# A change to a kernel

A Trainium2 kernel in Tile. Each change is traced through the code before it is run; then its result is given, and at the end why.

## The inputs

From the reference program:

~~~python
D_MODEL = 1024
BATCH = 1
SEQ = 512
DEPTH = 2
PLE_DIM = 256
EPS = 1e-6
MLA_HEADS = 4
MLA_Q_RANK = 384
MLA_KV_RANK = 256
MLA_NOPE = 128
MLA_ROPE = 64
MLA_V = 128
MLA_WIDTH = MLA_HEADS * MLA_V
ROPE_THETA = 10000.0
Q_BLOCK = 128
GLA_HEADS = 4
GLA_DK = 64
GLA_DV = 128
GLA_WIDTH = GLA_HEADS * GLA_DV
GLA_GATE_RANK = 16
GLA_TAU = 16.0
GLA_CHUNK = 64
D_MIX = MLA_WIDTH + GLA_WIDTH
IN_SPLITS = (
    MLA_Q_RANK,
    MLA_KV_RANK,
    MLA_ROPE,
    MLA_WIDTH,
    GLA_HEADS * GLA_DK,
    GLA_HEADS * GLA_DK,
    GLA_WIDTH,
    GLA_GATE_RANK,
    GLA_GATE_RANK,
    GLA_WIDTH,
)
D_IN = sum(IN_SPLITS)
HEAD_DIM = 64
N_ATTN_HEADS = 8
ATTN_WIDTH = N_ATTN_HEADS * HEAD_DIM
DILATED_PATTERNS = ((128, 1), (512, 4), (2048, 16))
NEG_INF = -1e30
N_DELTA_HEADS = 4
DELTA_DK = 128
DELTA_DV = 128
DELTA_K_WIDTH = N_DELTA_HEADS * DELTA_DK
DELTA_V_WIDTH = N_DELTA_HEADS * DELTA_DV
DELTA_CONV = 4
DELTA_CHUNK = 64
MIX_WIDTH = ATTN_WIDTH + DELTA_V_WIDTH
D_FF = 2816
def setup_inputs(seed=0):
    out = dict(first_inputs(seed))
    for name, value in second_inputs(seed + 1).items():
        if name != "x":
            out[name + "_2"] = value
    return out
def setup_inputs(seed=0):
    import zlib
    import numpy as np
    out = dict(_drawn_inputs(seed))
    spreads = {}
    factors = {'mla_q_norm': 8.0, 'mla_kv_norm': 8.0, 'ple_norm': 5.507, 'ffn_conv_b_2': 4.492}
    for name, (base, spread) in spreads.items():
        noise = np.random.default_rng([zlib.crc32(name.encode()), seed]).standard_normal(out[name].shape)
        drawn = base * np.exp(spread * noise) if base else spread * noise
        out[name] = __import__('jax').numpy.asarray(drawn.astype(out[name].dtype))
    for name, factor in factors.items():
        out[name] = (out[name] * factor).astype(out[name].dtype)
    return out
~~~

## The kernel

This version passes the check below. Parts that the changes do not touch are left out, as marked.

~~~python
from contextlib import ExitStack
import numpy as np
import concourse.bass as bass
import concourse.tile as tile
from concourse import mybir
F32 = mybir.dt.float32
F32R = mybir.dt.float32r
I32 = mybir.dt.int32
AF = mybir.ActivationFunctionType
ALU = mybir.AluOpType
AX = mybir.AxisListType
PSUM = bass.MemoryType.PSUM
DRAM = bass.MemoryType.DRAM
P = 128
SEQ = 512
NT = SEQ // P
D = 1024
KT = D // P
EPS = 1e-6
LAYERS = 2
D_FF = 2816
NPAIR = D_FF // P
NEG = -1e30
WR, WH, NRT = 2, 4, 4
# ... lines 25 to 29 left out
W_TOTAL = LAYERS * sum(W1_SIZES)
def shape_consts():
    r = np.arange(P)
    same = (r[:, None] // 64) == (r[None, :] // 64)
# ... lines 34 to 58 left out
    at, o = {}, 0
    for n, v in cst2.items():
        at[n] = (o, v.shape[1])
# ... lines 62 to 75 left out
N_GAIN = 13
# ... lines 77 to 80 left out
def body(ctx, tc, a, out, plan, n1=LAYERS, n2=LAYERS, dbg=None):
# ... lines 82 to 84 left out
    def pool(name, stack, bufs=1, **kw):
        return stack.enter_context(tc.tile_pool(name=name, bufs=bufs, reuse_waits="tile", **kw))
    acts = pool("acts", ctx)
    wts = pool("wts", ctx)
    ops = pool("ops", ctx)
    base = pool("base", ctx)
    wraw = pool("wraw", ctx)
    sml = pool("sml", ctx, bufs=4)
    wk = pool("wk", ctx, bufs=2)
    dr = ctx.enter_context(tc.tile_pool(name="dr", bufs=2, space=DRAM))
    psum = ctx.enter_context(tc.tile_pool(name="psum", bufs=1, space=PSUM))
    banks, turn = {}, {}
    def deal(**roles):
        banks.clear()
        banks.update(roles)
    def bank(role):
        b = banks[role]
        i = turn[role] = (turn.get(role, -1) + 1) % len(b)
        return psum.tile([P, 512], F32, tag=f"b{b[i]}", name=f"ps_{role}")
    deal(mm=(0, 1, 2, 3), tr=(4, 5, 6, 7))
    ident = base.tile([P, P], F32, name="ident")
    powm = base.tile([P, 4], F32, name="powm")
    nc.gpsimd.memset(powm, -0.5)
    ones = base.tile([P, 4], F32, name="ones")
# ... lines 109 to 111 left out
    def take(n, pick):
        o = off[0]
        off[0] += P * n
        plan.append((n, pick))
        with tc.high_priority(offset=lead[0]):
            raw = wraw.tile([P, 1024], F32, tag="wr", name="wr", bufs=WR)
            nc.sync.dma_start(raw[:, :n], a["w"][o:o + P * n].rearrange("(p n) -> p n", p=P))
            hi = wts.tile([P, 1024], F32R, tag="wh", name="wh", bufs=WH)
            lo = wts.tile([P, 1024], F32R, tag="wl", name="wl", bufs=WH)
            nc.scalar.copy(hi[:, :n], raw[:, :n])
            nc.vector.tensor_tensor(lo[:, :n], raw[:, :n], hi[:, :n].bitcast(F32), ALU.subtract)
        return hi, lo
    def take_n(name, l, cols, kts):
        c = len(cols)
        g = max(1, 1024 // c)
        res = []
        for i in range(0, len(kts), g):
            ks = kts[i:i + g]
            def pick(I, ks=ks):
                w = I[name][l][:, cols]
                return np.concatenate([w[k * P:(k + 1) * P] for k in ks], 1)
            hi, lo = take(c * len(ks), pick)
            for j in range(len(ks)):
                res.append((hi[:, j * c:(j + 1) * c], lo[:, j * c:(j + 1) * c]))
        return res
    def take_t(name, l, colsets, kt):
        def pick(I):
            w = I[name][l]
            return np.concatenate(
                [w[k * P:(k + 1) * P][:, c] for c in colsets for k in range(kt)], 1)
        hi, lo = take(P * kt * len(colsets), pick)
        res = []
        for i in range(len(colsets)):
            res.append([(hi[:, (i * kt + k) * P:(i * kt + k + 1) * P],
                         lo[:, (i * kt + k) * P:(i * kt + k + 1) * P]) for k in range(kt)])
        return res
    def mm3(ps, l, r, start, stop):
        nc.tensor.matmul(ps, l[0], r[0], start=start, stop=False)
        nc.tensor.matmul(ps, l[0], r[1], start=False, stop=False)
        nc.tensor.matmul(ps, l[1], r[0], start=False, stop=stop)
    def cut(pair, sl):
        return pair[0][:, sl], pair[1][:, sl]
    def tsl(t, n=P):
        return slice(t * n, (t + 1) * n)
    def v4(ap):
        return ap.rearrange("p (t c) -> p t c", t=NT)
    def mid(ap, n):
        return ap.unsqueeze(1).to_broadcast([ap.shape[0], n, ap.shape[1]])
    def end(ap, n):
        return ap.unsqueeze(2).to_broadcast([P, ap.shape[1], n])
    late = []
    def flush():
        with tc.high_priority(offset=0):
            while late:
                late.pop(0)()
    steps = []
    def later(n, fn):
        steps.append([n, fn])
    def tick():
        for s in steps:
            s[0] -= 1
        while True:
            due = [s for s in steps if s[0] <= 0]
            if not due:
                return
            steps.remove(due[0])
            due[0][1]()
    def settle():
        while steps:
            tick()
    def n_out(w, xk, c, evac, k_outer=False, then={}):
        nk = len(w)
        if k_outer:
            pss = [bank("mm") for _ in range(NT)]
            for k in range(nk):
                for t in range(NT):
                    mm3(pss[t][:, :c], cut(xk[k], tsl(t)), w[k], k == 0, k == nk - 1)
            for t in range(NT):
                evac(t, pss[t])
            return
        for t in range(NT):
            ps = bank("mm")
            for k in range(nk):
                mm3(ps[:, :c], cut(xk[k], tsl(t)), w[k], k == 0, k == nk - 1)
                tick()
            if late:
                late.pop(0)()
            evac(t, ps)
            if t in then:
                then[t]()
    def t_out(w, xk, evac):
        nk = len(w)
        ps = bank("mm")
        for k in range(nk):
            mm3(ps, w[k], xk[k], k == 0, k == nk - 1)
            tick()
        flush()
        evac(ps)
# ... lines 210 to 222 left out
    def t_out_halves(ws, xk):
        pss = [bank("mm") for _ in ws]
        for hf in range(2):
            sl = slice(hf * 256, hf * 256 + 256)
            for w, ps in zip(ws, pss):
                for k in range(len(w)):
                    mm3(ps[:, sl], w[k], cut(xk[k], sl), k == 0, k == len(w) - 1)
                flush()
        return pss
    def split(src, hi, lo):
        nc.scalar.copy(hi, src)
        nc.vector.tensor_tensor(lo, src, hi.bitcast(F32), ALU.subtract)
    def split_scaled(src, s, hi, lo):
        nc.scalar.activation(hi, src, AF.Copy, scale=s)
        nc.vector.scalar_tensor_tensor(lo, src, s, hi.bitcast(F32), ALU.mult, ALU.subtract)
    def flip(src, n=NT, role="tr", w=P):
        ps = bank(role)
        for j in range(n):
            nc.tensor.transpose(ps[:w, tsl(j)], src[:, tsl(j, w)], ident)
        return ps
    def rstd(ss, w, inv_n, pl=sml, bufs=4):
        r = pl.tile([P, 4], F32, tag="rstd", name="rstd", bufs=bufs)
        nc.gpsimd.tensor_scalar(r[:, :w], ss, inv_n, EPS, ALU.mult, ALU.add)
        r2 = sml.tile([P, 4], F32, tag="rstd2", name="rstd2")
        nc.gpsimd.tensor_tensor(r2[:, :w], r[:, :w], powm[:, :w], ALU.pow)
        return r2
    def sumsq(src, junk):
        ss = sml.tile([P, 1], F32, tag="ss", name="ss")
        nc.scalar.activation(junk, src, AF.Square, accum_out=ss)
        return ss
    H0, H1 = slice(0, 512), slice(512, 1024)
    def rstd2(halves, junk):
        ss = sml.tile([P, 2], F32, tag="ss2", name="ss2")
        r = sml.tile([P, 2], F32, tag="r2h", name="r2h")
        for i in range(2):
            nc.scalar.activation(junk[i], halves[i], AF.Square, accum_out=ss[:, i:i + 1])
            nc.gpsimd.tensor_scalar(r[:, i:i + 1], ss[:, i:i + 1], 1.0 / D, r[:, 0:1] if i else EPS, ALU.mult, ALU.add)
        r2 = sml.tile([P, 1], F32, tag="r2o", name="r2o")
        nc.gpsimd.tensor_tensor(r2, r[:, 1:2], powm[:, :1], ALU.pow)
        return r2
    def load_x(pl, src):
        x = pl.tile([P, NT, D], F32, name="x")
        for t in range(NT):
            nc.sync.dma_start(x[:, t], src[:, t])
        return x
    def gain_row(pl, i):
        g = pl.tile([P, D], F32, tag="gain", name="gain", bufs=2)
        nc.sync.dma_start(g, a["gain"][i:i + 1, :].partition_broadcast(P))
        return g
    def act_tiles():
        xh = [acts.tile([P, 4, SEQ], F32R, tag="xh", name="xh", bufs=2) for _ in range(2)]
        xl = [acts.tile([P, 4, SEQ], F32R, tag="xl", name="xl", bufs=2) for _ in range(2)]
        return xh, xl
    def op_tile(i, name, dt_=F32R):
        return ops.tile([P, 4, SEQ], dt_, tag=f"op{i}", name=name, bufs=2)
    def op_tiles():
        return [op_tile(0, "x2h") for _ in range(2)], [op_tile(1, "x2l") for _ in range(2)]
    def klist(xt):
        xh, xl = xt
        return [(xh[k // 4][:, k % 4], xl[k // 4][:, k % 4]) for k in range(KT)]
    def norm_t(halves, gain, t, xt, pl=wk, bufs=2, r=None):
        xn = [pl.tile([P, 512], F32, tag="xn", name="xn", bufs=bufs) for _ in range(2)]
        if r is None:
            r = rstd2(halves, xn)
        for h, sl in enumerate((H0, H1)):
            nc.vector.scalar_tensor_tensor(xn[h], halves[h], r, gain[:, sl], ALU.mult, ALU.mult)
        def flips():
            for h in range(2):
                ps = flip(xn[h])
                split(v4(ps), xt[0][h][:, :, tsl(t)], xt[1][h][:, :, tsl(t)])
        late.append(flips)
    def two(ap):
        return [ap[:, H0], ap[:, H1]]
    def tmp(n=512):
        return wk.tile([P, 512], F32, tag="th", name="th")[:, :n]
    def rope(src, cs, sn, dst):
        H = src.shape[1]
        t2 = tmp(H * 64).rearrange("p (h d) -> p h d", h=H)
        nc.vector.tensor_tensor(dst, src, mid(cs, H), ALU.mult)
        sv = src.rearrange("p h (s d) -> p h s d", s=2)
        for s in range(2):
            nc.vector.tensor_tensor(t2[:, :, tsl(s, 32)], sv[:, :, 1 - s], mid(sn[:, tsl(s, 32)], H), ALU.mult)
        nc.vector.tensor_tensor(dst, dst, t2, ALU.add)
    def silu2(src, dst, n):
        th = tmp(n)
        nc.scalar.activation(th, src, AF.Tanh, scale=0.5)
        nc.vector.scalar_tensor_tensor(dst, th, 1.0, src, ALU.add, ALU.mult)
    def heads(ap, h=4):
        return ap.rearrange("p (h d) -> p h d", h=h)
    def block1():
        with ExitStack() as c1:
            b1 = pool("b1", c1)
            CS = b1.tile([P, NT, 64], F32, name="CS")
            SN = b1.tile([P, NT, 64], F32, name="SN")
            cst1 = b1.tile([P, 96 + SEQ], F32, name="cst1")
            inv1, scan, diag2 = cst1[:, 0:32], cst1[:, 32:32 + SEQ], cst1[:, 32 + SEQ:96 + SEQ]
            icst1 = b1.tile([P, P], I32, name="icst1")
            amask = [b1.tile([P, NT, P], F32, name=f"amask{i}") for i in range(2)]
            xt = act_tiles()
            with ExitStack() as c0:
                p0 = pool("p0", c0)
                x = p0.tile([P, NT, D], F32, name="x")
# ... lines 325 to 327 left out
                xj = p0.tile([P, D], F32, name="xj")
                def norm0(t):
                    norm_t(two(x[:, t]), g, t, xt, p0, 2, rstd(sumsq(x[:, t], xj), 1, 1.0 / D, p0, 1)[:, 0:1])
# ... lines 331 to 343 left out
                posi = p0.tile([P, NT], I32, name="posi")
                nc.sync.dma_start(posi, a["pos"])
                posf = p0.tile([P, NT], F32, name="posf")
                nc.vector.tensor_copy(posf, posi)
                ang = p0.tile([P, NT, 32], F32, name="ang")
                kk = p0.tile([P, NT, 32], F32, name="kk")
                ki = p0.tile([P, NT, 32], I32, name="ki")
# ... lines 351 to 375 left out
    def rng1(i):
        return np.arange(o1[i], o1[i + 1])
    def first_w(l, kts=range(KT), before=()):
        return [*before, *take_n("w_in", l, np.concatenate([rng1(i) for i in (1, 2, 7, 8)]), kts)]
    def layer1(l, xt, xd, CS, SN, cst, pss):
# ... lines 381 to 383 left out
        with ExitStack() as cl:
# ... lines 385 to 387 left out
            par = pl.tile([P, 4], F32, name="par")
# ... lines 389 to 391 left out
            def gt(tag, n):
                return pc.tile([P, SEQ], F32, tag=tag, name=tag, bufs=n)
            def pair4(i, name):
                return [op_tile(i, name) for _ in range(2)]
            def pairs(hl):
                return [(hl[0][:, k], hl[1][:, k]) for k in range(4)]
            qn = pair4(0, "qn")
            cqh, cql = pair4(1, "cq")
            qr = pl.tile([P, 4, SEQ], F32R, name="qr")
            kr = [pl.tile([P, SEQ], F32R, name=f"kr{i}") for i in range(2)]
            early = pl.tile([P, 2048], F32, tag="vmh", name="early", bufs=1)
# ... lines 403 to 406 left out
            lgr = pl.tile([P, 1024], F32R, name="lgr")
# ... lines 408 to 410 left out
            gqk = pl.tile([P, 4, SEQ], F32, tag="gqk", name="gqk", bufs=1)
            gq, gk = (gqk[:, 0], gqk[:, 1]), (gqk[:, 2], gqk[:, 3])
            gv = pc.tile([P, NT, 512], F32, name="gv")
            sgg = pc.tile([P, NT, 512], F32, name="sgg")
            sga = pl.tile([P, 4, SEQ], F32, name="sga")
            F, B = slice(0, 64), slice(64, 128)
            yt = []
            nbias = pl.tile([P, 4], F32, name="nbias")
# ... lines 419 to 436 left out
            def gla_scale(h):
                b = gs[h]["b"]
                bv = b.rearrange("p (n c) -> p n c", c=64)
                ref = sml.tile([P, 3, 8], F32, tag="ref", name="ref", bufs=2)
# ... lines 441 to 446 left out
                dec = sml.tile([P, 8], F32, tag="dec", name="dec", bufs=3)
# ... lines 448 to 463 left out
            def gla_scores(h):
# ... lines 465 to 469 left out
                A = amask[h % 2]
# ... lines 471 to 478 left out
            def gla_state(h):
# ... lines 480 to 485 left out
                S = pc.tile([P, 8, P], F32, tag="S", name="S", bufs=1)
# ... lines 487 to 497 left out
            def gla_own(h):
                gs[h]["o"] = o = bank("og")
                for t in range(NT):
                    nc.tensor.matmul(o[:, tsl(t)], gs[h]["A"][:, t], gv[:, t, tsl(h)], start=t == 0, stop=False)
            def gla_past(h):
                o, qe, S = (gs[h][n] for n in ("o", "qe", "S"))
                for n in range(8):
                    nc.tensor.matmul(o[tsl(n % 2, 64), tsl(n // 2)], qe[:, tsl(n, 64)], S[:, n],
                                     start=False, stop=n >= 6)
            def gla_norm(h):
                o = gs[h]["o"]
                y = gt("y", 1)
                ss = sml.tile([P, 4], F32, tag="ss4", name="ss4")
                for t in range(NT):
                    nc.scalar.activation(y[:, tsl(t)], o[:, tsl(t)], AF.Square, accum_out=ss[:, t:t + 1])
                r = rstd(ss, 4, 1.0 / P)
                for t in range(NT):
                    nc.scalar.activation(y[:, tsl(t)], o[:, tsl(t)], AF.Copy, scale=r[:, t:t + 1])
                nc.vector.tensor_tensor(sgg[:, :, tsl(h)], v4(y), sgg[:, :, tsl(h)], ALU.mult)
            def gla_out(h):
                ps = bank("og")
                for t in range(NT):
                    nc.tensor.transpose(ps[:, tsl(t)], sgg[:, t, tsl(h)], ident)
                split(ps, yt[0][1][:, h], yt[1][1][:, h])
            ckh = pc.tile([P, 2, SEQ], F32R, name="ckh")
            ckl = pc.tile([P, 2, SEQ], F32R, name="ckl")
            def normed(ps, n, gain):
                x = tmp(n)
                r = rstd(sumsq(ps[:, :n], x), 1, 1.0 / n)
                nc.vector.scalar_tensor_tensor(x, ps[:, :n], r[:, 0:1], gain, ALU.mult, ALU.mult)
                return x
            def ev_q(t, ps):
                x = normed(ps, 384, q_gain)
                def flips():
                    pt = flip(x, 3)
                    split(heads(pt[:, :384], 3), cqh[:, 0:3, tsl(t)], cql[:, 0:3, tsl(t)])
                late.append(flips)
            def ev_kv(t, ps):
                x = normed(ps, 256, kv_gain)
                rp = sml.tile([P, 160], F32, tag="rp", name="rp", bufs=1)
# ... lines 538 to 556 left out
            def ev_gg(t, ps):
                silu2(ps, sgg[:, t], 512)
                nc.vector.scalar_tensor_tensor(heads(sgg[:, t]), heads(sgg[:, t]), 0.5, mid(o_gain, 4),
                                               ALU.mult, ALU.mult)
            def do_gqk(j):
                for dst, i, s in ((gq, 4, 0.125), (gk, 5, 1.0)):
                    w, = take_t("w_in", l, [rng(i)[tsl(j)]], KT)
                    t_out(w, xk, lambda ps, d=dst[j], s=s: nc.scalar.activation(d, ps, AF.Copy, scale=s))
            def do_ga(h):
                w, = take_t("w_in", l, [rng(3)[tsl(h)]], KT)
                t_out(w, xk, lambda ps: silu2(ps, sga[:, h], 512))
# ... lines 568 to 571 left out
            def do_qn(hp):
                ws = take_t("w_uq", l, [nope(2 * hp), nope(2 * hp + 1)], 3)
                for i, w in enumerate(ws):
                    t_out(w, cq, lambda ps, h=2 * hp + i: split_scaled(ps, qs, qn[0][:, h], qn[1][:, h]))
            def ev_qr(t, ps):
                both = tmp()
                src, rq = both[:, 0:256], both[:, 256:512]
                nc.scalar.activation(src, ps[:, :256], AF.Copy, scale=qs)
                rope(heads(src), CS[:, t], SN[:, t], heads(rq))
                pt = flip(rq, 4, w=64)
                nc.scalar.copy(qr[F, :, tsl(t)], v4(pt[F]))
                nc.vector.tensor_tensor(qr[B, :, tsl(t)], v4(pt[F]), qr[F, :, tsl(t)].bitcast(F32), ALU.subtract)
            kn = []
            def do_kn():
                kn.extend(pair4(1, "kn"))
                ws = take_t("w_ukv", l, [np.arange(h * 256, h * 256 + P) for h in range(4)], 2)
                for h, w in enumerate(ws):
                    t_out(w, ck, lambda ps, h=h: split(ps, kn[0][:, h], kn[1][:, h]))
            vm = []
            def do_vm():
                vm.append(pl.tile([P, NT, 512], F32R, tag="vmh", name="vmh", bufs=1))
                vm.append(pl.tile([P, NT, 512], F32R, tag="gqk", name="vml", bufs=1))
                n_out(take_n("w_ukv", l, np.concatenate([np.arange(h * 256 + P, h * 256 + 256) for h in range(4)]),
                             range(2)), ck, 512, lambda t, ps: split_scaled(ps, 0.5, vm[0][:, t], vm[1][:, t]))
# ... lines 596 to 636 left out
            def scores(h, hf):
                es = []
                for i in range(2):
# ... lines 640 to 644 left out
                    mx = sml.tile([P, 1], F32, tag="mx", name="mx")
                    nc.vector.tensor_reduce(mx, s, AX.X, ALU.max, negate=True)
                    e = pa.tile([P, 512], F32, tag="e", name="e", bufs=EB)
                    ls = sml.tile([P, 1], F32, tag="ls", name="ls")
# ... lines 649 to 653 left out
            def weigh(es):
                ph = pa.tile([P, NT, 256], F32R, tag="ph", name="ph", bufs=PB)
                pl_ = pa.tile([P, NT, 256], F32R, tag="pl", name="pl", bufs=PB)
                for b in range(2):
                    ps = bank("pt")
                    for j in range(2):
                        for i in range(2):
                            nc.tensor.transpose(ps[:, tsl(2 * j + i)], es[i][:, tsl(2 * b + j)], ident)
                    split(heads(ps, 2), ph[:, 2 * b:2 * b + 2], pl_[:, 2 * b:2 * b + 2])
                return ph, pl_
            def values(h, hf, pp):
                sl = slice(hf * 256, hf * 256 + 256)
                o = bank("o")[:, :256]
                for j in range(NT):
                    mm3(o, (vm[0][:, j, tsl(h)], vm[1][:, j, tsl(h)]), (pp[0][:, j], pp[1][:, j]), j == 0, j == NT - 1)
                y = pa.tile([P, 256], F32, tag="y", name="y", bufs=2)
                nc.vector.tensor_tensor(y, o, sga[:, h, sl], ALU.mult)
                split(y, yt[0][0][:, h, sl], yt[1][0][:, h, sl])
# ... lines 672 to 683 left out
        with ExitStack() as co:
# ... lines 685 to 692 left out
                def ev(t, ps, c=c):
                    xs = x[:, t, c * 512:c * 512 + 512]
                    nc.vector.tensor_tensor(xs, ps, xs, ALU.add)
                    if c == 1:
                        with tc.high_priority(offset=0):
                            norm_t(two(x[:, t]), g, t, x2)
# ... lines 699 to 701 left out
            pj = [po.tile([P, NT, 512], F32, name=f"pj{c}") for c in range(2)]
# ... lines 703 to 709 left out
            xn = dr.tile([P, NT, D], F32, tag="xd", name="xd")
            for c in range(2):
                w = take_n("w_ple_gate", l, np.arange(c * 512, c * 512 + 512), range(KT))
                def ev(t, ps, c=c):
# ... lines 714 to 718 left out
                    if c == 1:
                        with tc.high_priority(offset=150):
                            if last:
                                xn_ = [po.tile([P, 512], F32, tag="xn", name="xn", bufs=4) for _ in range(2)]
# ... lines 723 to 732 left out
    def rng2(i):
        return np.arange(o2[i], o2[i + 1])
    def z_w(l, j):
        two_ = [rng2(i)[2 * j:2 * j + 2] for i in (7, 8)]
        return take_n("w_in_2", l, np.concatenate([rng2(6)[j * 256:j * 256 + 256], *two_]), range(KT))
    def block2(xt, xd, pss):
        with ExitStack() as c2:
            b2 = pool("b2", c2)
            def rt():
                return b2.tile([P, SEQ], F32, tag="rt", name="rt", bufs=NRT)
            par = []
            row = []
            for l in range(LAYERS):
                p_ = b2.tile([P, PAR2], F32, name=f"par2_{l}")
                nc.sync.dma_start(p_, a["par2"][l])
                par.append(p_)
                r_ = b2.tile([P, ROW2], F32, name=f"row2_{l}")
                nc.sync.dma_start(r_, a["row2"][l:l + 1, :].partition_broadcast(P))
                row.append(r_)
            dA = [dr.tile([P, 4, 256], F32, name=f"dA{l}", bufs=1) for l in range(LAYERS)]
            dT = [[dr.tile([P, 4, 256], F32, name=f"dT{l}{i}", bufs=1) for i in range(2)] for l in range(LAYERS)]
            zt = tmp()
            nc.gpsimd.memset(zt, 0.0)
            for l in range(n2):
# ... lines 757 to 763 left out
    def mix2(l, rt, xt, par, row, dA, dT, pss):
# ... lines 765 to 767 left out
        with ExitStack() as cm:
            pm = pool(f"pm{l}", cm)
            deal(mm=(0, 1, 2), tr=(3,), d=(4, 5, 6, 7), pv=(4,), qv=(5,), dS=(6, 7), po=(3,),
                 s=(0, 1, 4), pt=(2, 5), o=(3,), mo=(6, 7))
            cst2 = pm.tile([P, CONSTS["cst2"].shape[1]], F32, name="cst2")
            nc.sync.dma_start(cst2, a["cst2"])
            def cc(n):
                return cst2[:, CST2[n][0]:CST2[n][0] + CST2[n][1]]
            def gt(tag, n):
                return pm.tile([P, SEQ], F32, tag=tag, name=tag, bufs=n)
            def dt():
                return gt("dt", 8)
            def s16(nm):
                return pm.tile([P, 4, NT], F32, name=nm)
            def f16(ap):
                return ap.rearrange("p h t -> p (h t)")
            F, B = slice(0, 64), slice(64, 128)
            HF = (F, B)
            def b64(ap):
                return ap.rearrange("p (n c) -> p n c", c=64)
            d_gain, a_log, dt_b = row[:, 0:128], row[:, 128:132], row[:, 132:136]
            half_w = pm.tile([P, 48], F32, name="half_w")
# ... lines 790 to 793 left out
            for j in range(2):
                def ev(t, ps, j=j):
                    zs, th = z[t][:, tsl(j, 256)], tmp(256)
                    hs = slice(2 * j, 2 * j + 2)
                    silu2(ps[:, :256], th if j else zs, 256)
# ... lines 799 to 817 left out
            nc.vector.tensor_scalar(beta, beta, 0.5, 0.5, ALU.mult, ALU.add)
            nc.vector.tensor_tensor(aa, aa, end(dt_b, NT), ALU.add)
            nc.scalar.activation(e1, aa, AF.Abs)
            nc.scalar.activation(e1, e1, AF.Exp, scale=-1.0)
# ... lines 822 to 824 left out
            ea = pm.tile([P, 4], F32, name="ea")
            nc.scalar.activation(ea, a_log, AF.Exp)
            nc.vector.tensor_scalar(ea, ea, -1.0, None, ALU.mult)
            nc.vector.tensor_tensor(graw, sp, end(ea, NT), ALU.mult)
            ngraw = s16("ngraw")
            nc.vector.tensor_scalar(ngraw, graw, -1.0, None, ALU.mult)
            decl = pm.tile([P, 4, NT, 2], F32, name="decl")
            kd, eg = s16("kd"), s16("eg")
            def decays():
                ps = bank("d")
                nc.tensor.matmul(ps[:, 0:16], cc("tri"), f16(graw), start=True, stop=True)
                nc.tensor.matmul(ps[:, 16:32], cc("same"), f16(graw), start=True, stop=True)
# ... lines 837 to 840 left out
                        nc.tensor.matmul(pd[:, hs, :, u ^ g], cc("same")[:, 64 * u:64 * u + 1].to_broadcast([P, P]),
                                         graw[:, hs], start=True, stop=True)
                nc.vector.tensor_copy(f16(eg), ps[:, 0:16])
                nc.vector.tensor_tensor(f16(kd), ps[:, 16:32], f16(eg), ALU.subtract)
                nc.scalar.activation(kd, kd, AF.Exp)
                nc.scalar.activation(eg, eg, AF.Exp)
                nc.scalar.activation(decl, pd, AF.Exp)
            later(6, decays)
            ordered = cm.enter_context(ExitStack())
            ordered.enter_context(tc.manual_schedule(engines={mybir.EngineType.PE}))
            def conv_silu(m, ps, dst):
                with tc.high_priority(offset=0):
                    conv_silu_(m, ps, dst)
            def chunks(ap):
                return ap.rearrange("p (t u c) -> p t u c", t=NT, u=2)
            def conv_silu_(m, ps, dst):
                acc = gt("cv", 5)
                nc.scalar.activation(acc, ps, AF.Copy, scale=half_w[:, 4 * m + 3:4 * m + 4])
                for j in range(1, 4):
                    nc.vector.scalar_tensor_tensor(acc[:, j:], ps[:, :SEQ - j], half_w[:, 4 * m + 3 - j:4 * m + 4 - j],
                                                   acc[:, j:], ALU.mult, ALU.add)
                th = tmp()
                nc.scalar.activation(th, acc, AF.Tanh)
                if m % 4 < 2:
                    nc.vector.scalar_tensor_tensor(dst, th, 1.0, acc, ALU.add, ALU.mult)
                else:
                    for u in range(2):
                        nc.vector.scalar_tensor_tensor(chunks(dst)[:, :, 1 - u], chunks(th)[:, :, u], 1.0,
                                                       chunks(acc)[:, :, u], ALU.add, ALU.mult)
            def dn(m, dst):
                w, = take_t("w_in_2", l, [o_[3] + np.arange(m * P, m * P + P)], KT)
                t_out(w, xk, lambda ps: conv_silu(m, ps, dst))
            low = {"A": 0, "qT": 0, "ET": 1, "kN": 1}
            def set4(tag, dt_=F32):
                if tag in low:
                    return op_tile(low[tag], tag, dt_)
                return pm.tile([P, 4, SEQ], dt_, tag=tag, name=tag, bufs=1)
            def rows(ap):
                return [ap[:, i] for i in range(4)]
            wT_, ET_, kN, qT = set4("A"), set4("ET"), rows(set4("kN")), rows(set4("qT"))
            nc.gpsimd.memset(ET_, 0.0)
            kT = rows(set4("kT"))
            EA = set4("lo")
            E, A = EA[:, 0:2], EA[:, 2:4]
            ssk, ssq = s16("ssk"), s16("ssq")
            sv, sa, sk = s16("sv"), s16("sa"), s16("sk")
            cq, cq2 = s16("cq"), s16("cq2")
            def k_rows(h):
                nc.scalar.copy(kN[h], flip(kT[h]))
                sq = tmp()
                for t in range(NT):
                    nc.scalar.activation(sq[:, tsl(t)], kN[h][:, tsl(t)], AF.Square, accum_out=ssk[:, h, t:t + 1])
                rk = rstd(ssk[:, h], 4, 1.0)
                nc.vector.tensor_tensor(sv[:, h], beta[:, h], rk[:, :4], ALU.mult)
                nc.vector.tensor_tensor(sa[:, h], sv[:, h], rk[:, :4], ALU.mult)
                nc.vector.tensor_tensor(sk[:, h], sa[:, h], eg[:, h], ALU.mult)
            def k_heads():
                for h in range(4):
                    dn(4 + h, kT[h])
                    later(10, lambda h=h: k_rows(h))
                    if h % 2:
                        later(2 if h == 1 else 1, lambda g=h // 2: log_decays(g))
                        later(11, lambda g=h // 2: k_scores(g))
            tri = cc("tri")
            dk = [None, None]
            def log_decays(g):
                M = bank("d")
# ... lines 908 to 918 left out
            def k_scores(g):
                G, d = bank("d"), dk[g]
                for i in range(8):
                    for p in HF:
                        kc = chunks(kT[2 * g + i // NT])[:, i % NT, HF.index(p)]
                        nc.tensor.matmul(G[p, tsl(i, 64)], kc, kc, start=True, stop=True)
                nc.vector.tensor_tensor(d, d, G, ALU.mult)
                nc.vector.tensor_tensor(b64(A[:, g]), b64(d), end(f16(sa[:, 2 * g:2 * g + 2]), 64), ALU.mult)
                nc.sync.dma_start(dA[:, 2 * g:2 * g + 2], A[:, g].rearrange("p (h c) -> p h c", h=2))
                if g:
                    invert()
            def diag(d, u):
                row_ = 4 * 256
                return bass.AP(d.tensor, d.offset + 16 * (u * row_ + u % 4), [[64, 16], [row_, 16], [1, 16]])
            def invert():
                LR = dt().rearrange("p (b r c) -> p b r c", b=2, r=16)
# ... lines 935 to 937 left out
                nc.sync.dma_start(Rb, a["eye16"])
                tmpb = tmp(256).rearrange("p (r c) -> p r c", r=16)
                for j in range(15):
                    n = 15 - j
# ... lines 942 to 950 left out
            def q_rows(h):
                ps = bank("d")[:, :256]
                for t in range(NT):
                    for u, p in enumerate(HF):
                        nc.tensor.matmul(ps[p, tsl(t, 64)], chunks(kT[h])[:, t, u], chunks(qT[h])[:, t, u],
                                         start=True, stop=True)
                for u, p in enumerate(HF):
                    nc.vector.tensor_tensor(chunks(ET_[p, h])[:, :, u], b64(ps[p]), b64(E[p, h // 2, tsl(h % 2, 256)]),
                                            ALU.mult)
                sq, ps = tmp(), flip(qT[h])
                for t in range(NT):
                    nc.scalar.activation(sq[:, tsl(t)], ps[:, tsl(t)], AF.Square, accum_out=ssq[:, h, t:t + 1])
                rq = rstd(ssq[:, h], 4, 1.0)
                nc.vector.tensor_scalar(cq[:, h], rq[:, :4], float(P ** -0.5), None, ALU.mult)
                nc.vector.tensor_tensor(cq2[:, h], cq[:, h], cq[:, h], ALU.mult)
            vs = rows(set4("vs"))
            aqT = pm.tile([P, 4, SEQ], F32, name="aqT")
            akT = pm.tile([P, 4, SEQ], F32, name="akT")
            av = pm.tile([P, NT, SEQ], F32, name="av")
            cs2 = gt("cs", 1)
            nc.sync.dma_start(cs2, a["rope"])
            cos, sin = v4(cs2[:, 0:256]), v4(cs2[:, 256:512])
            w_v = []
            def ev_a(dst, s):
                def ev(t, ps):
                    r = gt("cv", 5)
                    rope(heads(ps, 8), cos[:, t], sin[:, t], heads(r, 8))
                    def turned():
                        nc.scalar.activation(dst[:, :, tsl(t)], v4(flip(r)), AF.Copy, scale=s)
                        if dst is akT and t == NT - 1:
                            operands()
                    later(7, turned)
                return ev
            def v_rows(t, role="mm"):
                ps = bank(role)
                for k in range(KT):
                    mm3(ps, cut(xk[k], tsl(t)), w_v[k], k == 0, k == KT - 1)
                    tick()
                nc.scalar.copy(av[:, t], ps)
            def halves(f):
                ps = bank("d"), bank("d")
                for i in range(8):
                    for p, b in zip(HF, ps):
                        f(i, p, b)
                return tuple(zip(HF, ps))
            uN = []
            def merge_start():
                uN.append(pm.tile([P, NT, SEQ], F32, tag="kT", name="uN", bufs=1))
                for g in range(2):
                    merge(g, 46 + 2 * g)
            def merge(g, wait):
                T, TT = dt(), dt()
                for x, d in ((T, dT[0]), (TT, dT[1])):
                    nc.sync.dma_start(x.rearrange("p (h c) -> p h c", h=2), d[:, 2 * g:2 * g + 2])
                X, Tk = dt(), dt()
                As = Tk, A[:, g]
                for A_, m in zip(As, ("m16", "m32")):
                    nc.gpsimd.tensor_tensor(b64(A_), b64(A[:, g]), mid(cc(m), 8), ALU.mult)
                def left(A_):
                    for p, ps in halves(lambda i, p, b: nc.tensor.matmul(
                            b[p, tsl(i, 64)], A_[p, tsl(i, 64)], TT[p, tsl(i, 64)], start=True, stop=True)):
                        nc.scalar.copy(X[p], ps[p])
                def right():
                    for p, ps in halves(lambda i, p, b: nc.tensor.matmul(
                            b[p, tsl(i, 64)], T[p, tsl(i, 64)], X[p, tsl(i, 64)], start=True, stop=True)):
                        nc.vector.tensor_tensor(TT[p], TT[p], ps[p], ALU.subtract)
                def turn():
                    for j in range(2):
                        ps = bank("d")
                        for t in range(NT):
                            nc.tensor.transpose(ps[F, tsl(t)], TT[:, tsl(NT * j + t, 64)], ident)
                        for u, p in enumerate(HF):
                            nc.scalar.copy(b64(T[p, tsl(j, 256)]), chunks(ps[F])[:, :, u])
                def last():
                    right()
                    nc.vector.tensor_tensor(b64(Tk), b64(TT), end(f16(sk[:, 2 * g:2 * g + 2]), 64), ALU.mult)
                def values_():
                    for j in range(2):
                        h = 2 * g + j
                        ps = bank("d"), bank("d")
                        for t in range(NT):
                            for p, b in zip(HF, ps):
                                nc.tensor.matmul(b[p, tsl(t)], TT[p, tsl(NT * j + t, 64)], vs[h][p, tsl(t)],
                                                 start=True, stop=True)
                        for p, b in zip(HF, ps):
                            nc.scalar.copy(uN[0][p, :, tsl(h)], v4(b[p]))
                def keys():
                    for u, (p, ps) in enumerate(halves(lambda i, p, b: nc.tensor.matmul(
                            b[:, tsl(i, 64)], kN[2 * g + i // NT][p, tsl(i % NT)], Tk[p, tsl(i, 64)],
                            start=True, stop=True))):
                        for j in range(2):
                            nc.scalar.activation(chunks(wT_[:, 2 * g + j])[:, :, u], b64(ps[:, tsl(j, 256)]), AF.Copy,
                                                 scale=-1.0)
                    for h in (2 * g, 2 * g + 1):
                        nc.vector.tensor_tensor(v4(kN[h]), v4(kN[h]), end(kd[:, h], P), ALU.mult)
                    if g:
                        later(3, scan_start)
                for i, fn in enumerate((lambda: left(As[0]), right, turn, lambda: left(As[1]), last, values_, keys)):
                    later(wait + 4 * i, fn)
            order = [(g, 2 * g + j) for j in range(2) for g in range(2)]
            Ss, vns, qvs = [], [], []
            def state():
                Ss.append(pm.tile([P, 4, P], F32, tag="S", name="S", bufs=3))
                return Ss[-1]
            def scan_start():
                nc.gpsimd.memset(state(), 0.0)
                chunk(0)
            def chunk(n):
                t, u = n // 2, n % 2
                if u == 0:
                    vns.append(gt("vn", 3))
                    qvs.append(bank("qv"))
                vn, qv, pv, S = vns[t], qvs[t], bank("pv"), Ss[n]
                for g, h in order:
                    nc.tensor.matmul(pv[HF[u ^ g], tsl(h)], chunks(wT_[:, h])[:, t, u ^ g], S[:, h], start=True, stop=True)
                for g in range(2):
                    p, c = HF[u ^ g], tsl(g, 256)
                    nc.vector.tensor_tensor(vn[p, c], uN[0][p, t, c], pv[p, c], ALU.add)
                for g, h in order:
                    nc.tensor.matmul(qv[HF[u ^ g], tsl(h)], chunks(qT[h])[:, t, u ^ g], S[:, h], start=True, stop=True)
                if n < 7:
                    nc.gpsimd.tensor_tensor(state(), S, end(decl[:, :, t, u], P), ALU.mult)
                    later(2, lambda: update(n))
                else:
                    later(4, lambda: delta_norm(NT - 1))
                if u:
                    nc.vector.tensor_tensor(v4(uN[0][:, t]), v4(qv), end(eg[:, :, t], P), ALU.mult)
            def update(n):
                t, u = n // 2, n % 2
# ... lines 1080 to 1087 left out
                if u == 0 and t:
                    delta_norm(t - 1)
                later(3, lambda: chunk(n + 1))
            def delta_norm(t):
                oN = uN[0][:, t]
                po = bank("po")
                for h in range(4):
                    nc.tensor.matmul(po[:, tsl(h)], ET_[:, h, tsl(t)], vns[t][:, tsl(h)], start=True, stop=True)
                nc.vector.tensor_tensor(oN, oN, po, ALU.add)
                sq = dt()
                nc.scalar.activation(sq, oN, AF.Square)
                ss = sml.tile([P, 4], F32, tag="ss4", name="ss4")
                nc.vector.tensor_reduce(ss, v4(sq), AX.X, ALU.add)
                nc.vector.tensor_tensor(ss, ss, cq2[:, :, t], ALU.mult)
                r = rstd(ss, 4, 1.0 / P)
                r2 = sml.tile([P, 4], F32, tag="r2", name="r2")
                nc.vector.tensor_tensor(r2, r[:, :4], cq[:, :, t], ALU.mult)
                nc.vector.tensor_tensor(v4(oN), v4(oN), end(r2, P), ALU.mult)
                nc.vector.tensor_tensor(oN, oN, z[t], ALU.mult)
                if t == NT - 1:
                    operands()
            def delta_out(t):
                ps = flip(uN[0][:, t], role="mo")
                yh, yl = yt[0][1][:, :, tsl(t)], yt[1][1][:, :, tsl(t)]
                split(v4(ps)[:, 0:2], yh[:, 0:2], yl[:, 0:2])
                for i, o in (HF, HF[::-1]):
                    split(v4(ps)[:, 2:4, i], yh[:, 2:4, o], yl[:, 2:4, o])
            qs, ks = [], []
            ready = []
            def operands():
                ready.append(1)
                if len(ready) < 2:
                    return
                qs.extend([set4("A", F32R), set4("qT", F32R)])
                ks.extend([(set4("kN", F32R), set4("vs", F32R)), (set4("ET", F32R), set4("lo", F32R))])
                for own, oth, qx, (kx, lx) in ((F, B, qs[0], ks[0]), (B, F, qs[1], ks[1])):
                    nc.scalar.copy(kx[own], akT[own])
                    nc.sync.dma_start(kx[oth].bitcast(F32), kx[own].bitcast(F32))
                    nc.vector.tensor_tensor(lx[own], akT[own], kx[own].bitcast(F32), ALU.subtract)
                    nc.sync.dma_start(lx[oth].bitcast(F32), lx[own].bitcast(F32))
                    nc.scalar.copy(qx[own], aqT[own])
                    nc.vector.tensor_tensor(qx[oth], aqT[own], qx[own].bitcast(F32), ALU.subtract)
            yt = []
            k_heads()
            for h in range(4):
                dn(h, qT[h])
                later(10, lambda h=h: q_rows(h))
            for h in range(4):
                vT = gt("cv", 5)
                dn(8 + h, vT)
                later(10, lambda h=h, vT=vT: nc.vector.tensor_tensor(v4(vs[h]), v4(flip(vT)), end(sv[:, h], P), ALU.mult))
            lead[0] = 30
            n_out(take_n("w_in_2", l, rng(0), range(KT)), xk, 512, ev_a(aqT, 0.125))
            n_out(take_n("w_in_2", l, rng(1), range(KT)), xk, 512, ev_a(akT, 1.0))
            w_v.extend(take_n("w_in_2", l, rng(2), range(KT)))
            for t in range(2):
                v_rows(t)
# ... lines 1145 to 1152 left out
            def scores(qt, hs):
                with tc.high_priority(offset=0):
                    return scores_(qt, hs)
            def scores_(qt, hs):
# ... lines 1157 to 1160 left out
                for i, h in enumerate(hs):
# ... lines 1162 to 1165 left out
                    mx = sml.tile([P, 1], F32, tag="mx2", name="mx2", bufs=6)
                    sm = sml.tile([P, 1], F32, tag="sm2", name="sm2", bufs=6)
# ... lines 1168 to 1174 left out
            def weigh(qt, hs, e):
                n = (qt + 1) * P * len(hs)
                p_ = gt("cv", 5)
                nc.scalar.copy(p_[:, :n], flip(e, n // P, role="pt")[:, :n])
                return p_
            def values(qt, pair, o):
                c = qt + 1
                for j in range(c):
                    for h, p_, i in pair:
                        nc.tensor.matmul(o[tsl(h % 2, 64), tsl(h // 2)], av[:, j, tsl(h, 64)], p_[:, tsl(i * c + j)],
                                         start=j == 0, stop=j == qt)
            def finish(qt, o):
                split(v4(o), yt[0][0][:, :, tsl(qt)], yt[1][0][:, :, tsl(qt)])
            def project(t):
                ps = bank("mo")
                for k in range(KT):
                    mm3(ps, cut(klist(yt)[k], tsl(t)), wo[k], k == 0, k == KT - 1)
                nc.scalar.copy(mix0[t], ps)
# ... lines 1193 to 1198 left out
            IV = [2 + 2 * i for i in range(NT - 2)]
            IO = range(6, 6 + NT)
            for i in range(len(units) + D2):
# ... lines 1202 to 1213 left out
                if i - D2 >= 0:
                    qt, hs, end_ = units[i - D2]
                    pend.extend((h, st[i - D2], j) for j, h in enumerate(hs))
                    if len(pend) == 2:
                        if qt not in per:
                            per[qt] = bank("o")
                        values(qt, pend, per[qt])
# ... lines 1221 to 1229 left out
    PART = (14, 8)
    def ffn2(l, rt, xd, par, yk, mix0):
        with ExitStack() as cf:
# ... lines 1233 to 1238 left out
            xm = dr.tile([P, NT, D], F32, tag="xm", name="xm")
            def half():
                return pf.tile([P, 512], F32, tag="mt", name="mt", bufs=8)
            def add_norm(t, m, g, src, dst):
                xs = pf.tile([P, D], F32, tag="xs", name="xs", bufs=2)
                nc.sync.dma_start(xs, src[:, t])
                r = rstd2(m, [tmp(), tmp()])
                for h, sl in enumerate((H0, H1)):
                    nc.vector.tensor_tensor(m[h], m[h], g[:, sl], ALU.mult)
                for h, sl in enumerate((H0, H1)):
                    nc.vector.scalar_tensor_tensor(m[h], m[h], r, xs[:, sl], ALU.mult, ALU.add)
                    nc.sync.dma_start(dst[:, t, sl], m[h])
            def ev(t, ps):
                m = [mix0[t], half()]
                nc.scalar.copy(m[1], ps)
                with tc.high_priority(offset=80):
                    add_norm(t, m, g1, xd, xm)
                    norm_t(m, g2, t, x2)
# ... lines 1257 to 1260 left out
            def conv(m, ps):
                acc = rt()
                nc.scalar.activation(acc, ps, AF.Identity, scale=par[:, w0 + 3 * m + 2:w0 + 3 * m + 3],
                                     bias=par[:, b0 + m:b0 + m + 1])
                for j in (1, 2):
                    nc.vector.scalar_tensor_tensor(acc[:, j:], ps[:, :SEQ - j],
                                                   par[:, w0 + 3 * m + 2 - j:w0 + 3 * m + 3 - j], acc[:, j:],
                                                   ALU.mult, ALU.add)
                return acc
# ... lines 1270 to 1273 left out
            for part, npair in enumerate(PART):
                hid = klist(act_tiles()) if part == 0 else []
                while len(hid) < npair:
                    hid.append((pf.tile([P, SEQ], F32R, tag="hh", name="hh", bufs=8),
                                pf.tile([P, SEQ], F32R, tag="hl", name="hl", bufs=8)))
                def w_in(m):
                    return take_t("ffn_w_in_2", l, [np.arange(m * P, m * P + P)], KT)[0]
# ... lines 1281 to 1294 left out
                if part == 1:
                    g3 = gain_row(pf, 11 + l)
                    if not last:
                        xo = dr.tile([P, NT, D], F32, tag="xd", name="xd")
# ... lines 1299 to 1302 left out
                    def ev(t, ps, c=c, part=part):
                        if part == 0:
                            nc.scalar.copy(fp[t][c], ps)
                            return
                        nc.vector.tensor_tensor(fp[t][c], fp[t][c], ps, ALU.add)
                        if c == 1:
                            with tc.high_priority(offset=40):
                                add_norm(t, fp[t], g3, xm, out if last else xo)
                                if not last:
                                    norm_t(fp[t], g4, t, x3)
# ... lines 1313 to 1323 left out
GAINS = ["ln_mix", "ple_norm", "final_norm", "norm_pre_mix_2", "norm_post_mix_2", "norm_pre_ffn_2", "norm_post_ffn_2"]
# ... lines 1325 to 1346 left out
def weight_stream(plan, I):
    return np.concatenate([np.ascontiguousarray(pick(I)).reshape(-1) for _, pick in plan])
def kernel(**inputs):
    import concourse.bacc as _bacc
    from concourse.bass_utils import run_bass_kernel_spmd as _run
    I = {n: np.asarray(v) for n, v in inputs.items()}
    nc = _bacc.Bacc("TRN2", target_bir_lowering=False, num_devices=1, dynamic_dma_scratch_size=1024)
    arrays, args = {}, {}
    for name, v in host_arrays(I).items():
        arrays[f"in_{name}"] = v
        args[name] = nc.dram_tensor(f"in_{name}", v.shape, mybir.dt.from_np(v.dtype), kind="ExternalInput").ap()
    args["w"] = nc.dram_tensor("in_w", (W_TOTAL,), F32, kind="ExternalInput").ap()
    out = nc.dram_tensor("out_0", (P, NT, D), F32, kind="ExternalOutput").ap()
# ... lines 1360 to 1367 left out
~~~

## The check

Each version is built for the chip and then run in the instruction-level simulator with its race detector on. The run must end, and the outputs must be finite and agree with the reference within bounds. A version can fail by a data race, a semaphore race, a deadlock, NaN or inf, wrong values, a read of memory that it has not written, or a refusal by the build. The simulator fills memory that was never written with NaN and refuses most reads of bytes that still belong to an earlier tile. Tile gives a tile its slot at its first write; tiles of one tag take their slots in the order in which the code first writes them, while other ready work may be reordered; a deadlock over slots is found when the kernel is built.

## Change 1, to the kernel above

~~~diff
--- before.py
+++ after.py
@@ -845,7 +845,7 @@
                 nc.scalar.activation(kd, kd, AF.Exp)
                 nc.scalar.activation(eg, eg, AF.Exp)
                 nc.scalar.activation(decl, pd, AF.Exp)
-            later(6, decays)
+            later(16, decays)
             ordered = cm.enter_context(ExitStack())
             ordered.enter_context(tc.manual_schedule(engines={mybir.EngineType.PE}))
             def conv_silu(m, ps, dst):
@@ -957,7 +957,7 @@
                 for u, p in enumerate(HF):
                     nc.vector.tensor_tensor(chunks(ET_[p, h])[:, :, u], b64(ps[p]), b64(E[p, h // 2, tsl(h % 2, 256)]),
                                             ALU.mult)
-                sq, ps = tmp(), flip(qT[h])
+                sq, ps = tmp(), flip(qT[h], role="d")
                 for t in range(NT):
                     nc.scalar.activation(sq[:, tsl(t)], ps[:, tsl(t)], AF.Square, accum_out=ssq[:, h, t:t + 1])
                 rq = rstd(ssq[:, h], 4, 1.0)
@@ -997,7 +997,7 @@
             def merge_start():
                 uN.append(pm.tile([P, NT, SEQ], F32, tag="kT", name="uN", bufs=1))
                 for g in range(2):
-                    merge(g, 46 + 2 * g)
+                    merge(g, 34 + 2 * g)
             def merge(g, wait):
                 T, TT = dt(), dt()
                 for x, d in ((T, dT[0]), (TT, dT[1])):
@@ -1130,12 +1130,12 @@
             yt = []
             k_heads()
             for h in range(4):
-                dn(h, qT[h])
-                later(10, lambda h=h: q_rows(h))
-            for h in range(4):
                 vT = gt("cv", 5)
                 dn(8 + h, vT)
-                later(10, lambda h=h, vT=vT: nc.vector.tensor_tensor(v4(vs[h]), v4(flip(vT)), end(sv[:, h], P), ALU.mult))
+                later(14, lambda h=h, vT=vT: nc.vector.tensor_tensor(v4(vs[h]), v4(flip(vT)), end(sv[:, h], P), ALU.mult))
+            for h in range(4):
+                dn(h, qT[h])
+                later(17, lambda h=h: q_rows(h))
             lead[0] = 30
             n_out(take_n("w_in_2", l, rng(0), range(KT)), xk, 512, ev_a(aqT, 0.125))
             n_out(take_n("w_in_2", l, rng(1), range(KT)), xk, 512, ev_a(akT, 1.0))
~~~

### Trace

1. The hunks in order.
 - `later(6, decays)` becomes 16: `decays` writes `eg`, `kd` and `decl` through role `d` (banks 4 to 7).
 - `q_rows`: the flip of `qT[h]` moves from role `tr` (bank 3) to role `d`.
 - `merge(g, 46 + 2 * g)` becomes `34 + 2 * g`, so seven steps per g come 12 ticks earlier. They touch role `d`, `vs`, `kN` and `uN` (tag `kT`, bufs=1).
 - The v heads now precede the q heads. Their delay goes from 10 to 14, that of `q_rows` from 10 to 17. Tag `cv` (5 slots), `vs`, `qT`, `kT` and `ET_` are touched.

2. Tick clock. Each `dn` runs `t_out` with 8 k tiles, so 8 ticks. K heads end at ticks 8, 16, 24, 32. The v heads end at 40, 48, 56, 64 and the q heads at 72, 80, 88, 96. Before the change q ended at 40 to 64 and v at 72 to 96.

3. Does `decays` still precede its readers? It fires at tick 16. `k_rows(0)` reads `eg` at 8+10=18, and `log_decays(0)` fires at 16+2=18. Both come later. Part of `decays` and `log_decays` is left out, but the printed write of `eg` precedes its read in `sa[:, h], eg[:, h]`. Closed.

4. Does the v path have its scalars? `k_rows(3)` writes `sv[:, 3]` at 32+10=42. The v closures run at 54, 62, 70, 78, after every `sv`. They write `vs[0]` to `vs[3]`. Closed.

5. Does `cv` run out? First writes go acc0, vT0, acc1, vT1, acc2, vT2, acc3, vT3, with 5 slots. Even if acc3, the seventh, needed the slot of vT0, that is read at tick 54, while acc3 comes after tick 64. The q accumulators at 72, 80, 88, 96 need at worst vT1 (62) and vT2 (70). The first `r` tiles of `ev_a` come later still, and vT3 is read at 78. No cycle here.

6. Does the new flip in `q_rows` clobber its first `ps`? The score product is consumed by the multiply into `ET_` before the name is rebound, and `bank("d")` hands out the next bank. Squares read the new `ps` on ScalarE, which may read PSUM. Legal.

7. When does the merge run? `k_scores(1)` fires at 32+11=43 and calls `invert()`. The call of `merge_start` is in the left-out part of `invert`. Taking an offset d from tick 43: left 77+d, right 81+d, turn 85+d, left 89+d, last 93+d, `values_` 97+d, keys 101+d for g=0, and two ticks more for g=1. `vs[3]` at 78 is ready.

8. What does `values_` write? `nc.scalar.copy(uN[0][p, :, tsl(h)], v4(b[p]))`. `uN` is made with `tag="kT", bufs=1`, the slot of `kT = rows(set4("kT"))`. That slot is free only after every read of `kT`. `q_rows` reads it: `nc.tensor.matmul(ps[p, tsl(t, 64)], chunks(kT[h])[:, t, u], ...)`. Its ticks are now 72+17=89, 97, 105 and 113. Before the change they were 50, 58, 66, 74, and `values_` stood at 109+d, safely behind.

9. Followed with d=0. At 97 `values_(0)` takes four `d` banks for j=0 and 1, and its ScalarE copies into `uN` wait for the release of `kT`. At 99 `values_(1)` takes the `d` banks again. Each tag `b4` to `b7` has one buffer, so its matmuls wait for those copies. The PE is under `tc.manual_schedule(engines={mybir.EngineType.PE})`, so `q_rows(2)` at 105 and `q_rows(3)` at 113 stand behind those matmuls. The copies wait for `q_rows(3)`, and `q_rows(3)` waits for the copies: a cycle.

10. How much offset would undo it? `values_(0)` would have to follow tick 113, so d of about 16 or more. The old waits put `values_(0)` at 109+d, just past the last `vs` write at 106, which fits d near 0. The left-out line keeps this short of proof.

11. The scan, at d=0: `keys` of g=1 at 103, chunk 0 at 106, chunk n at 106+5n. `qT[3]` is written at 96. `delta_norm(0)` comes from `update(2)` at 118, after `q_rows(3)` writes `ET_` and `cq2` at 113. The `qv` tile on bank 5 is used at 106 and 111 and drained at 111, before `q_rows(3)` takes `d` banks. These spots hold; only the `kT` slot fails.

12. Weighing: the swap delays the last reads of `kT` from 74 to 113 while the first write of `uN` moves from 109 to 97. Tile's dependency tracking would make the write wait rather than race or overwrite, so stale data is less likely than a slot cycle found at build. The forecast is a deadlock, with the unseen call of `merge_start` as the remaining doubt.

Verdict before the run: it deadlocks (chance of passing: 18 in 100).

### Result

The version deadlocked.

~~~text
DeadlockException: Deadlock detected!
Tile cs_8623 (needed by I-8624, InstDMACopy from kernel.py::1150) is waiting for a slot of tag 'cs' (without tag= or offset=, a tile's tag is its name) of pool 'pm0' (bufs=1); all of that tag's slots are held by cs_6759.
Tile wh_8253 (needed by I-8255, InstTensorCopy from kernel.py::121) is waiting for a slot of tag 'wh' (without tag= or offset=, a tile's tag is its name) of pool 'wts' (bufs=4); all of that tag's slots are held by wh_7757, wh_7763, wh_7769, wh_7775.
Tile uN_7234 (needed by I-7793, InstTensorCopy from kernel.py::1036) is waiting for a slot of tag 'kT' of pool 'pm0' (bufs=1); all of that tag's slots are held by kT_6746.
Tile ps_d_7807 (needed by I-7808, InstMatmult from kernel.py::955) is waiting for a slot of tag 'b7' of pool 'psum' (bufs=1); all of that tag's slots are held by ps_d_7783.
Tile wr_8263 (needed by I-8264, InstDMACopy from kernel.py::118) is waiting for a slot of tag 'wr' (without tag= or offset=, a tile's tag is its name) of pool 'wraw' (bufs=2); all of that tag's slots are held by wr_8251, wr_8257.
If the tiles on a line above must be live at the same time, raise bufs= for their tag or give some of them another tag.
  line 1361, in kernel: with tile.TileContext(nc) as tc, ExitStack() as ctx:
~~~

## Trying a fix

Steps 8 and 9 found it. `uN_7234`, needed by copy I-7793 at line 1036, waits for `kT_6746`. The `q_rows` matmul I-7808 at line 955 must still read `kT`, but needs bank `b7`, held by `ps_d_7783` of `values_`. Wait 34 needs to exceed 50.

~~~diff
--- before.py
+++ after.py
@@ -998,5 +998,5 @@
                 uN.append(pm.tile([P, NT, SEQ], F32, tag="kT", name="uN", bufs=1))
                 for g in range(2):
-                    merge(g, 34 + 2 * g)
+                    merge(g, 52 + 2 * g)
             def merge(g, wait):
                 T, TT = dt(), dt()
~~~

With `merge_start` at tick 43, `values_(0)` fires at 115, after `q_rows(3)` at 113, so every read of `kT` precedes the copies in PE order. The scan starts at 124 and its last `delta_norm` fires at 163, before the final `akT` turn at 167, so `operands` keeps its place. The `d` banks are free of `q_rows` before `qv` is held. The hidden call of `merge_start` and the left-out tail remain the doubt. Chance of passing: 85 in 100.

The patched version passed the check.

The run confirms that this order builds and passes the check; it was not run on a chip. The patch cures the slot cycle. It gives up the earlier merge: wait 52 is later than the original 46, while the swap of heads stays. Delaying `values_` and `keys` alone is another place, not run. The bound of 50 guesses that the left-out part of `invert` calls `merge_start` directly.

## Why change 1 failed

The deciding rule is that a tile takes its slot at its first write, and a one-slot tag gives it only after the last read of the tile before. `tc.manual_schedule` makes the written order of the PE part of that wait. In the first kernel order protected these lines: every `q_rows` came before `values_`. The `cs`, `wh` and `wr` lines likely are work backed up behind the cycle.

On a chip. The build stops while the instructions are being ordered, so no program exists and nothing reaches a chip.

The trace in hindsight. The forecast was right. Steps 8 and 9 decided it, with the right tag and banks.

Step 9 is incomplete: `q_rows(1)` also falls at 97, and likely is the blocked one, since its step enters the list after `values_(0)`. The PE then stops before `values_(1)` is reached.

Step 10 rested on the left-out call of `merge_start`. The result settles that `values_` came before the last reads of `kT`. Its "about 16 or more" is loose: at 16 `values_(0)` would share tick 113 with `q_rows(3)` and, being earlier in the list, run first. The wait of 52 in the patched version leaves a gap of two ticks, if that call is direct. No second fault showed.

To carry over. When heads are reordered or delays changed in a hand-ordered PE stream, recount the tick of the last read of each single-slot tile against the first write of the tile that reuses its tag, including steps that share a tick.
